# A change to a kernel

A Trainium2 kernel in raw Bass. Each change is traced through the code before it is run; then its result is given, and at the end why.

## The inputs

From the reference program:

~~~python
D_MODEL = 1024
BATCH = 1
SEQ = 1024
DEPTH = 2
CHUNK = 64
Q_BLOCK = 128
HEAD_DIM = 64
EPS = 1e-5
NEG = -1e30
A_HEADS = 4
A_V_DIM = 2 * HEAD_DIM
B_HEADS = 4
B_KV_HEADS = 2
B_GROUP = B_HEADS // B_KV_HEADS
B_WINDOW = 128
B_WIN_CHUNKS = B_WINDOW // CHUNK
C_HEADS = 4
N_ALIBI = A_HEADS + B_HEADS
D_MIX = A_HEADS * A_V_DIM + B_HEADS * HEAD_DIM + C_HEADS * HEAD_DIM
D_FF = 4 * D_MODEL
SPLIT_SIZES = (
    A_HEADS * 2 * HEAD_DIM,
    A_HEADS * 2 * HEAD_DIM,
    A_HEADS * A_V_DIM,
    B_HEADS * HEAD_DIM,
    B_KV_HEADS * HEAD_DIM,
    B_KV_HEADS * HEAD_DIM,
    C_HEADS * HEAD_DIM,
    C_HEADS * HEAD_DIM,
    C_HEADS * HEAD_DIM,
    C_HEADS,
)
D_IN = sum(SPLIT_SIZES)
kernel_name = "hybrid_diff_swa_sink_fox_block"
_drawn_inputs = setup_inputs
def setup_inputs(seed: int = 0) -> dict:
    key = jax.random.key(seed)
    ks = jax.random.split(key, 13)
    nrm = jax.random.normal
    f32 = jnp.float32
    x = nrm(ks[0], (BATCH, SEQ, D_MODEL), f32)
    w_in = nrm(ks[1], (DEPTH, D_MODEL, D_IN), f32) * D_MODEL ** -0.5
    a_lambda = 0.1 * nrm(ks[2], (DEPTH, 4, HEAD_DIM), f32)
    a_subln = 1.0 + 0.02 * nrm(ks[3], (DEPTH, A_V_DIM), f32)
    b_sinks = 0.5 * nrm(ks[4], (DEPTH, B_HEADS), f32)
    c_fbias = 3.0 + 0.5 * nrm(ks[5], (DEPTH, C_HEADS), f32)
    w_out = nrm(ks[6], (DEPTH, D_MIX, D_MODEL), f32) * D_MIX ** -0.5
    g_mix = 1.0 + 0.02 * nrm(ks[7], (DEPTH, D_MODEL), f32)
    g_mlp = 1.0 + 0.02 * nrm(ks[8], (DEPTH, D_MODEL), f32)
    w_up = nrm(ks[9], (DEPTH, D_MODEL, D_FF), f32) * D_MODEL ** -0.5
    w_down = nrm(ks[10], (DEPTH, D_FF, D_MODEL), f32) * D_FF ** -0.5
    g_final = 1.0 + 0.02 * nrm(ks[11], (D_MODEL,), f32)
    return {"x": x, "w_in": w_in, "a_lambda": a_lambda, "a_subln": a_subln, "b_sinks": b_sinks,
            "c_fbias": c_fbias, "w_out": w_out, "g_mix": g_mix, "g_mlp": g_mlp,
            "w_up": w_up, "w_down": w_down, "g_final": g_final}
def setup_inputs(seed=0):
    import zlib
    import numpy as np
    out = dict(_drawn_inputs(seed))
    spreads = {}
    factors = {'a_subln': 4.618, 'b_sinks': 37.517, 'g_final': 23.147, 'c_fbias': 22.976, 'g_mlp': 4.792}
    for name, (base, spread) in spreads.items():
        noise = np.random.default_rng([zlib.crc32(name.encode()), seed]).standard_normal(out[name].shape)
        drawn = base * np.exp(spread * noise) if base else spread * noise
        out[name] = __import__('jax').numpy.asarray(drawn.astype(out[name].dtype))
    for name, factor in factors.items():
        out[name] = (out[name] * factor).astype(out[name].dtype)
    return out
~~~

## The kernel

This version passes the check below. Parts that the changes do not touch are left out, as marked.

~~~python
import math
from contextlib import ExitStack
import numpy as np
import concourse.bass as bass
from concourse import mybir
F32 = mybir.dt.float32
F32R = mybir.dt.float32r
ALU = mybir.AluOpType
ACT = mybir.ActivationFunctionType
AX = mybir.AxisListType
P = 128
BANK = 512
KB = 1024
def hybrid_encoder(nc, x, w_in, a_lambda, a_subln, b_sinks, c_fbias, w_out, g_mix, g_mlp,
                   w_up, w_down, g_final, out):
    _, S, D = x.shape
    DEPTH = w_in.shape[0]
    HD = a_lambda.shape[2]
    AH, BH, CH = 4, b_sinks.shape[1], c_fbias.shape[1]
# ... lines 20 to 23 left out
    NC = D // P
    NQ = S // P
    GROUPS = F // D
    assert (S, D, HD, F) == (1024, 1024, 64, 4096) and NC == 8 and NQ == 8
    PAIRS = 8
    SPLIT = 1 + 3 * (PAIRS - 1) + 1
    NPART = SPLIT - 1
    NOUT = NC
    NSLAB = SPLIT + NOUT + GROUPS * 2 * NC
    OFF_AK = AH * 2 * HD
    OFF_AV = 2 * OFF_AK
    OFF_BQ = OFF_AV + AH * 2 * HD
# ... lines 36 to 52 left out
    CREDIT = 2
    SLOPE_A = [2.0 ** (-8.0 * (2 * h + 1) / (AH + BH)) for h in range(AH)]
    SLOPE_B = [2.0 ** (-8.0 * (2 * h + 2) / (AH + BH)) for h in range(BH)]
# ... lines 56 to 62 left out
    class Run:
        def __init__(self, groups, parity):
# ... lines 65 to 74 left out
            at = 0
# ... lines 76 to 111 left out
    x_rows = x[0].rearrange("(b p) d -> p b d", p=P)
    out_rows = out[0].rearrange("(b p) d -> p b d", p=P)
    x_saved = nc.dram_tensor("x_saved", (P, NC * S), F32, kind="Internal").ap()
    with ExitStack() as ctx:
        def sem(name):
            return ctx.enter_context(nc.semaphore(name))
        base = (nc.sbuf_base + 31) // 32 * 32
        def place(name, shape, offset, dtype=F32):
            return nc.alloc_sbuf_tensor_at(name, shape, dtype, offset=base + offset)
        W_AT, H_AT, PART_AT, PROBS_AT, PT_AT = 0, 20 * KB, 84 * KB, 132 * KB, 148 * KB
        TMP_AT, RMS_AT, GATE_AT, X_AT, T_AT = 156 * KB, 160 * KB, 164 * KB, 168 * KB, 200 * KB
        w_raw = place("w_raw", [P, NC, P], W_AT)
        w_hi = place("w_hi", [P, 2, NC, P], W_AT + 4 * KB, F32R)
        w_lo = place("w_lo", [P, 2, NC, P], W_AT + 12 * KB, F32R)
        h_hi = place("h_hi", [P, NC, S], H_AT, F32R)
        h_lo = place("h_lo", [P, NC, S], H_AT + 32 * KB, F32R)
        q_hi = place("q_hi", [P, 2, S], PART_AT, F32R)
        q_lo = place("q_lo", [P, 2, S], PART_AT + 8 * KB, F32R)
        k_hi = place("k_hi", [P, 2, S], PART_AT + 16 * KB, F32R)
        k_lo = place("k_lo", [P, 2, S], PART_AT + 24 * KB, F32R)
        v_parts = place("v_parts", [P, 2, NQ, 2, P], PART_AT + 32 * KB, F32R)
        probs = place("probs", [P, 4, S], PROBS_AT)
        pt_hi = place("pt_hi", [P, NQ, P], PT_AT, F32R)
        pt_lo = place("pt_lo", [P, NQ, P], PT_AT + 4 * KB, F32R)
        mix_hi = place("mix_hi", [P, NC, S], PART_AT, F32R)
        mix_lo = place("mix_lo", [P, NC, S], PART_AT + 32 * KB, F32R)
        u_hi = place("u_hi", [P, NC, S], PART_AT, F32R)
# ... lines 139 to 152 stand in the diff
        def small(name, shape, dtype=F32):
            t = place(name, shape, cursor[0], dtype)
            cursor[0] += (4 * int(np.prod(shape[1:])) + 31) // 32 * 32
            assert base + cursor[0] <= nc.sbuf_usable_end
            return t
        ident = small("ident", [P, P])
        ones = small("ones", [P, 1])
        far = small("far", [P, S])
        near = small("near", [P, 2 * P])
        causal = small("causal", [P, P])
        NPAR = (2 * DEPTH + 1) * NC
        param = small("param", [P, 64])
        mix_gain = small("mix_gain", [P, DEPTH * NC])
        q_scale = small("q_scale", [P, PAIRS])
        slope = small("slope", [P, 16])
        neg_slope = small("neg_slope", [P, 16])
        sink_raw = small("sink_raw", [P, DEPTH * BH])
        sink = small("sink", [P, DEPTH * 4])
        neg_lam = small("neg_lam", [P, DEPTH])
# ... lines 172 to 177 stand in the diff
        sink_exp = small("sink_exp", [P, 8])
        inv_sum = small("inv_sum", [P, 8])
        lam_ratio = small("lam_ratio", [P, 8])
        o_sq = small("o_sq", [P, AH * NQ])
        o_inv = small("o_inv", [P, AH * NQ])
        o_sq_now = small("o_sq_now", [P, 2 * NQ])
        slope_now = small("slope_now", [P, 4])
        wait_slot = small("wait_slot", [P, 1])
        cum_q = small("cum_q", [P, NQ * CH])
        par_raw = place("par_raw", [64, P], TMP_AT)
        ps = [ctx.enter_context(nc.psum_tensor(f"ps{i}", [P, 2 * BANK], F32)) for i in range(4)]
        w_loaded = sem("w_loaded")
        w_hi_done = sem("w_hi_done")
        w_split = sem("w_split")
        slab_done = sem("slab_done")
        evacuated = sem("evacuated")
        x_loaded = [sem(f"x_loaded{i}") for i in range(4)]
        x_turned = sem("x_turned")
        x_ready = sem("x_ready")
        squared = sem("squared")
        sq_added = sem("sq_added")
        h_hi_done = sem("h_hi_done")
        h_split = sem("h_split")
        ss_done = sem("ss_done")
        rms_done = sem("rms_done")
# ... lines 203 to 216 left out
        cum_out = sem("cum_out")
        scored = sem("scored")
        scores_read = sem("scores_read")
# ... lines 220 to 228 left out
        pt_split = sem("pt_split")
# ... lines 230 to 238 left out
        mix_split = sem("mix_split")
        setup_pool = sem("setup_pool")
        setup_dve = sem("setup_dve")
        setup_act = sem("setup_act")
        setup_pe = sem("setup_pe")
        par_loaded = sem("par_loaded")
        bc_loaded = sem("bc_loaded")
        out_done = sem("out_done")
        block = ctx.enter_context(nc.Block())
        def w_dram(matrix, l):
            return matrix[l].rearrange("(c p) n -> p c n", p=P)
        def slab_no(region, m, j):
            return 2 * m + j + (SPLIT if region else 0)
        def ring_free(region, m, j):
            if region and isinstance(m, int) and m == 0:
                return SPLIT + CREDIT
# ... lines 255 to 264 stand in the diff
                for g in (g_mix, g_mlp):
                    sp.dma_start(par_raw[r:r + NC, :], g[l].rearrange("(c p) -> c p", p=P)).then_inc(par_loaded, 16)
                    r += NC
# ... lines 268 to 277 stand in the diff
                    sp.dma_start(dst, src).then_inc(w_loaded, 16)
# ... lines 279 to 285 stand in the diff
                    if c0 is None:
                        at = OFF_BQ + (HD if s == SPLIT - 1 else 0)
                        parts = [(w_raw[:, :, g * HD:(g + 1) * HD],
                                  win[:, :, at + 2 * HD * g:at + 2 * HD * g + HD]) for g in range(2)]
# ... lines 290 to 297 stand in the diff
                    load_proj(s)
                wo = w_dram(w_out, l).rearrange("p c (m j n) -> m j p c n", j=2, n=P)
                for j in range(2):
                    load(l, SPLIT + j, halves(wo[0, j]))
                half = NC // 2
                for i in range(2):
                    sp.wait_ge(y_turned, NC * l + half * (i + 1))
                    sp.dma_start(xt[:, half * i:half * (i + 1)].rearrange("p c s -> p (c s)"),
                                 x_saved[:, half * S * i:half * S * (i + 1)]).then_inc(x_back[i], 16)
                with sp.Fori(1, NOUT // 2) as m:
                    for j in range(2):
                        load(l, slab_no(1, m, j), halves(wo[m, j]))
# ... lines 310 to 318 left out
            for i in range(4):
                w = D // 4
                sp.wait_ge(rows_done, 2 * (i + 1))
                sp.dma_start(out_rows[:, :, i * w:(i + 1) * w], rows[:, :, i * w:(i + 1) * w]).then_inc(out_done, 16)
            sp.wait_ge(out_done, 4 * 16)
        @block.gpsimd
        def _(pool):
            pool.memset(par_raw[:], 0.0).then_inc(setup_pool, 1)
            pool.memset(ident[:], 0.0).then_inc(setup_pool, 1)
            pool.memset(causal[:], 0.0).then_inc(setup_pool, 1)
            pool.iota(far[:], [[-1, S]], base=S - P, channel_multiplier=1,
                      allow_small_or_imprecise_dtypes=True).then_inc(setup_pool, 1)
            pool.iota(near[:], [[-1, 2 * P]], base=P, channel_multiplier=1,
                      allow_small_or_imprecise_dtypes=True).then_inc(setup_pool, 1)
            pool.wait_ge(setup_pool, 5)
            pool.affine_select(out=ident[:], in_=ident[:], compare_op=ALU.not_equal, fill=1.0, base=0,
                               pattern=[[-1, P]], channel_multiplier=1).then_inc(setup_pool, 1)
            pool.affine_select(out=causal[:], in_=causal[:], compare_op=ALU.is_ge, fill=NEG, base=0,
                               pattern=[[-1, P]], channel_multiplier=1).then_inc(setup_pool, 1)
            def add_squares(n0, c, slot):
                pool.wait_ge(squared, n0 + (c + 1))
                if isinstance(c, int) and c == 0:
                    nc.gpsimd.tensor_tensor(sq_sum[:], ring[slot][:], ones[:, 0:1].to_broadcast([P, S]),
                                            ALU.mult).then_inc(sq_added, 1)
                else:
                    pool.wait_ge(sq_added, n0 + (c + CREDIT))
                    nc.gpsimd.tensor_tensor(sq_sum[:], sq_sum[:], ring[slot][:], ALU.add).then_inc(sq_added, 1)
# ... lines 346 to 354 stand in the diff
                    nc.gpsimd.tensor_tensor(o, o, o_inv[:, n * NQ:(n + 1) * NQ].unsqueeze(2).to_broadcast([P, NQ, P]),
                                            ALU.mult).then_inc(o_scaled, 1)
                norm_squares(2 * NC * l + NC)
                norm_squares(2 * NC * l + 2 * NC)
        @block.scalar
        def _(act):
            def split_w(l, region, m, j):
                act.wait_ge(w_loaded, 32 * NSLAB * l + 32 * slab_no(region, m, j) + 32)
                act.wait_ge(slab_done, NSLAB * l + ring_free(region, m, j))
                nc.scalar.activation(w_hi[:, j], w_raw[:], ACT.Copy).then_inc(w_hi_done, 1)
            def prepare(n0, gain, c, slot):
                act.wait_ge(sq_added, n0 + c + 1)
                nc.scalar.activation(ring[slot][:], xt[:, c], ACT.Square).then_inc(squared, 1)
# ... lines 368 to 386 stand in the diff
                    nc.scalar.activation(w_hi[:, j], w_raw[:], ACT.Copy).then_inc(w_hi_done, 1)
# ... lines 388 to 399 stand in the diff
                g_in, g_tmp = cum[96:P], gate_tmp[96:P]
                bias = param[96:P, bass.ds(l + (NPAR + DEPTH), 1)]
                nc.scalar.activation(g_tmp, g_in, ACT.Abs, bias=bias)
                act.drain()
# ... lines 404 to 409 stand in the diff
                part_high(2, k_hi[:, 0])
                def spread_out(head, n, p):
                    act.wait_ge(cum_ps, 5 * l + n)
                    nc.scalar.activation(o_out[:, B0 + head % 2], ps[p][:], ACT.Copy, scale=-1.0).then_inc(cum_out, 1)
                act.wait_ge(x_spilled, 16 * l + 16)
                spread_out(0, 1, 3)
                act.wait_ge(cum_ps, 5 * l + 2)
                nc.scalar.activation(cum_q[:].rearrange("p (b h) -> p b h", h=CH),
                                     ps[2][:, 0:NQ * 32].rearrange("p (b h) -> p b h", h=32)[:, :, 32 - CH:32],
                                     ACT.Copy).then_inc(cum_out, 1)
                split_proj(5, 1)
                spread_out(1, 3, 2)
                def values_high(pair, slot):
                    act.wait_ge(v_turned, (PAIRS - 1) * l + pair + 1)
                    nc.scalar.activation(v_parts[:, slot, :, 0], ps[1][:].rearrange("p (b d) -> p b d", d=P),
                                         ACT.Copy).then_inc(part_hi, 1)
                values_high(0, 0)
                def forget_bias(t, run, s0):
# ... lines 428 to 433 left out
                    nc.scalar.activation(probs[:, t % 4, 0:i * P], o_out[:, B0 + j, 0:i * P], ACT.Identity,
                                         bias=cum_q[:, i * CH + h:i * CH + h + 1]).then_inc(bias_done, 1)
                def probs_hi(s0, t, b0, blocks, wide):
                    if wide is not None:
                        act.wait_ge(first_turned, WIDE * l + wide + 1)
                        nc.scalar.activation(pt_hi[:, 0:NQ // 2], ps[2][:, 0:BANK].rearrange("p (b q) -> p b q", q=P),
                                             ACT.Copy).then_inc(first_hi, 1)
                        b0, blocks = NQ // 2, blocks - NQ // 2
                    act.wait_ge(turned, s0 + (t + 1 + CREDIT))
                    nc.scalar.activation(pt_hi[:, b0:b0 + blocks],
                                         ps[2][:, b0 * P:(b0 + blocks) * P].rearrange("p (b q) -> p b q", q=P),
                                         ACT.Copy).then_inc(pt_hi_done, 1)
                def store_o(s0, t, pair, grp, i, j, n):
                    act.wait_ge(o_summed, s0 + (t + 1))
                    sums = BANK * (t % 2) + 2 * P
                    if grp == "B":
                        for k in range(2):
                            at = i * P + (pair - B0) * HD
# ... lines 452 to 457 left out
                    at = i * P + (0 if j is None else HD * j)
                    o = ps[3][:, sums:sums + w]
                    inv = inv_sum[:, n % 8:n % 8 + 1]
                    if j is None:
                        nc.scalar.activation(ps[3][:, sums + P:sums + 2 * P], o, ACT.Square, scale=inv,
                                             accum_out=o_sq_now[:, t:t + 1])
                    nc.scalar.activation(o_out[:, pair, at:at + w], o, ACT.Copy, scale=inv).then_inc(o_stored, 1)
                def exponentials(m0, n, width, sl, sink_at=None):
                    act.wait_ge(max_done, m0 + (n + 1))
                    e = nc.scalar.activation(probs[:, n % 4, 0:width], probs[:, n % 4, 0:width], ACT.Exp,
                                             bias=neg_max[:, n % 8:n % 8 + 1], scale=sl,
                                             accum_out=row_sum[:, n % 8:n % 8 + 1])
                    if sink_at is not None:
                        e = nc.scalar.activation(sink_exp[:, n % 8:n % 8 + 1], sink[:, bass.ds(sink_at, 1)], ACT.Exp,
                                                 bias=neg_max[:, n % 8:n % 8 + 1], scale=sl)
                    e.then_inc(exp_done, 1)
                def attend(run, s0, m0, w0, pair0, slab0):
                    if run is RUN_C or run is RUN_CB:
                        forget_bias(0, run, s0)
                    for t in range(run.n + 2):
# ... lines 478 to 482 left out
                        def exp_of(k):
# ... lines 484 to 488 left out
                            else:
                                at = 2 * (pair0 + pp) + k + (j or 0)
# ... lines 491 to 528 left out
                for n, c in enumerate(MIX_CHUNK):
                    act.wait_ge(y_turned, NC * l + n + 1)
                    nc.scalar.activation(mix_hi[:, c], ps[2 + n % 2][:], ACT.Copy,
                                         scale=mix_gain[:, bass.ds(NC * l + c, 1)]).then_inc(mix_hi_done, 1)
                def prepared(n0, gain, m_slab, m, j, n_slab):
                    act.wait_ge(evacuated, NSLAB * l + n_slab + (1 + CREDIT))
# ... lines 535 to 539 left out
                def hidden(g, m, j):
                    act.wait_ge(evacuated, NSLAB * l + slab_no(1, NC * g + m + NC // 2, j) + (1 + CREDIT))
                    nc.scalar.activation(ring[j][:], ring[j][:], ACT.Square)
                    act.drain()
                    nc.scalar.activation(u_hi[:, 2 * m + j], ring[j][:], ACT.Copy).then_inc(relu_sq, 1)
# ... lines 545 to 574 left out
                down(GROUPS - 1, NC // 2 - 1, True)
            for c in range(NC):
                if c == 0:
                    act.wait_ge(evacuated, NSLAB * DEPTH + CREDIT)
                    act.wait_ge(sq_added, 2 * NC * DEPTH + NC)
                    nc.scalar.activation(ring[1][:], xt[:, NC - 1], ACT.Square).then_inc(squared, 1)
                if c == 4:
                    root_mean_square(2 * DEPTH + 1)
                if c >= 2:
                    act.wait_ge(y_turned, NC * DEPTH + c - 1)
                nc.scalar.activation(turn_in[c % 2], xt[:, c], ACT.Copy,
                                     scale=param[:, 2 * DEPTH * NC + c:2 * DEPTH * NC + c + 1]).then_inc(y_ready, 1)
# ... lines 587 to 592 stand in the diff
                for j, s in enumerate((s_lo, s_hi)):
                    V.memset(slope[:, 2 * q + j:2 * q + j + 1], s)
                    V.memset(neg_slope[:, 2 * q + j:2 * q + j + 1], -s)
                    V.memset(q_scale[j * HD:(j + 1) * HD, q:q + 1], HD ** -0.5 / s)
            V.memset(mix_gain[:], 1.0)
            dve.wait_ge(setup_pool, 5)
            for t in (far, near):
                V.scalar_tensor_tensor(out=t[:], in0=t[:], scalar=-1.0, in1=t[:], op0=ALU.mult, op1=ALU.min)
            V.drain()
            for t, w in ((far, S), (near, 2 * P)):
# ... lines 603 to 642 stand in the diff
            def result(l, region, m, j):
                dve.wait_ge(slab_done, NSLAB * l + slab_no(region, m, j) + (1 + CREDIT))
                return ps[j][:]
            def h_low(n0, gain, c):
                dve.wait_ge(h_hi_done, n0 + c + 1)
                V.scalar_tensor_tensor(out=h_lo[:, c], in0=xt[:, c], scalar=param[:, bass.ds(gain, 1)],
                                       in1=h_hi[:, c].bitcast(F32), op0=ALU.mult, op1=ALU.subtract).then_inc(h_split, 1)
            def invert_rms(n):
                dve.wait_ge(rms_done, n)
# ... lines 652 to 661 stand in the diff
                def part_low(s, lo, hi, src):
                    dve.wait_ge(part_hi, NPART * l + s)
                    V.tensor_tensor(lo, src, hi.bitcast(F32), ALU.subtract).then_inc(split_done, 1)
                def evacuate(s, pair, kind, p):
                    dve.wait_ge(slab_done, NSLAB * l + s + (1 + CREDIT))
                    if kind:
                        dve.wait_ge(split_done, NPART * l + (s - 1))
                    if kind == 0:
                        e = V.scalar_tensor_tensor(out=part[:], in0=ps[p][:], scalar=q_scale[:, bass.ds(pair, 1)],
                                                   in1=inv_rms[:], op0=ALU.mult, op1=ALU.mult)
                    else:
                        e = V.tensor_tensor(part[:], ps[p][:], inv_rms[:], ALU.mult)
# ... lines 674 to 682 stand in the diff
                dve.wait_ge(slab_done, NSLAB * l + 1 + CREDIT)
                V.tensor_tensor(cum[96:P], ps[0][96:P], inv_rms[96:P], ALU.mult).then_inc(evacuated, 1)
                dve.wait_ge(gate_log, l + 1)
                g_in, g_tmp = cum[96:P], gate_tmp[96:P]
                V.tensor_scalar(g_in, g_in, param[96:P, bass.ds(l + (NPAR + DEPTH), 1)], 0.0, ALU.add, ALU.min)
                V.drain()
                V.tensor_tensor(g_tmp, g_in, g_tmp, ALU.subtract)
# ... lines 690 to 695 stand in the diff
                evacuate(2, 0, 1, 0)
                split_proj(4, 0)
                part_low(2, k_lo[:, 0], k_hi[:, 0], part[:])
                evacuate(3, 0, 2, 1)
                split_proj(5, 1)
                values_low(3, 0)
                def probs_lo(s0, t, b0, blocks, wide):
                    if wide is not None:
                        dve.wait_ge(first_hi, WIDE * l + wide + 1)
                        V.tensor_tensor(pt_lo[:, 0:NQ // 2], ps[2][:, 0:BANK].rearrange("p (b q) -> p b q", q=P),
                                        pt_hi[:, 0:NQ // 2].bitcast(F32), ALU.subtract).then_inc(first_split, 1)
                        b0, blocks = NQ // 2, blocks - NQ // 2
                    dve.wait_ge(pt_hi_done, s0 + (t + 1))
                    V.tensor_tensor(pt_lo[:, b0:b0 + blocks],
                                    ps[2][:, b0 * P:(b0 + blocks) * P].rearrange("p (b q) -> p b q", q=P),
                                    pt_hi[:, b0:b0 + blocks].bitcast(F32), ALU.subtract).then_inc(pt_split, 1)
                def biased_max(s0, m0, t, back, n, width, bias, sc, sink_at=None, p0=0):
# ... lines 713 to 715 left out
                    at = n % 8
                    V.tensor_tensor_reduce(out=probs[:, n % 4, 0:width], in0=ps[0][:, p0:p0 + width], in1=bias, scale=1.0,
                                           scalar=-3e38, op0=ALU.add, op1=ALU.max, accum_out=row_max[:, at:at + 1])\
                        .then_inc(scores_read, 1)
                    V.drain()
# ... lines 721 to 727 left out
                def combine(m0, n, width):
# ... lines 729 to 731 left out
                    V.drain()
                    V.tensor_scalar(lam_ratio[:, c:c + 1], inv_sum[:, c + 1:c + 2], row_sum[:, c:c + 1],
                                    neg_lam[:, bass.ds(l, 1)], ALU.mult, ALU.mult)
                    V.drain()
                    V.scalar_tensor_tensor(out=probs[:, s, 0:width], in0=probs[:, s + 1, 0:width],
                                           scalar=lam_ratio[:, c:c + 1], in1=probs[:, s, 0:width],
                                           op0=ALU.mult, op1=ALU.add).then_inc(combined, 1)
                def invert_sum(m0, n, maps, with_sink):
                    dve.wait_ge(exp_done, m0 + (n + maps))
                    c = slice(n % 8, n % 8 + maps)
                    if with_sink:
                        V.tensor_tensor(row_sum[:, c], row_sum[:, c], sink_exp[:, c], ALU.add)
                        V.drain()
                    V.reciprocal(inv_sum[:, c], row_sum[:, c]).then_inc(combined, 1)
                def sum_values(s0, t, grp):
                    dve.wait_ge(pv_done, s0 + (t + 1))
                    maps, w = (2 if grp == "B" else 1), (P if grp == "A" else HD)
                    at = BANK * (t % 2)
# ... lines 750 to 752 left out
                def attend(run, s0, m0, w0, pair0, slab0):
                    for t in range(run.n + 2):
# ... lines 755 to 757 left out
                        def max_of(k):
# ... lines 759 to 763 left out
                            elif grp == "B":
                                at = 2 * (pair0 + pp) + k
# ... lines 766 to 853 left out
                def down(g, m, last):
                    for j in range(2):
# ... lines 856 to 858 left out
                        if last and not (isinstance(m, int) and j == 1):
                            dve.wait_ge(h_hi_done, 2 * NC * l + 2 * m + (2 * NC + j + 1))
                            V.scalar_tensor_tensor(out=h_lo[:, 2 * m + j], in0=xt[:, 2 * m + j],
                                                   scalar=param[:, bass.ds(2 * NC * l + 2 * m + (2 * NC + j), 1)],
                                                   in1=h_hi[:, 2 * m + j].bitcast(F32), op0=ALU.mult,
                                                   op1=ALU.subtract).then_inc(h_split, 1)
# ... lines 865 to 879 left out
            V.drain()
            for c in range(NC):
                dve.wait_ge(y_turned, NC * DEPTH + c + 1)
                V.tensor_tensor(rows[:, :, c * P:(c + 1) * P], ps[FINAL_PS[c % 3]][:].rearrange("p (b d) -> p b d", d=P),
                                rms_col[:].unsqueeze(2).to_broadcast([P, NQ, P]), ALU.mult).then_inc(rows_done, 1)
        @block.tensor
        def _(pe):
            def products(region, m, j, l, hi, lo, ready, count, between=None):
                pe.wait_ge(w_split, NSLAB * l + slab_no(region, m, j) + (1 + CREDIT))
                pe.wait_ge(evacuated, NSLAB * l + ring_free(region, m, j))
# ... lines 890 to 900 left out
            def turn(src, dst, count, done):
                for b in range(count):
                    tr = nc.tensor.transpose(dst[:, b * P:(b + 1) * P], src[:, b * P:(b + 1) * P], ident[:])
                tr.then_inc(done, 1)
            def sum_squares(n):
                pe.wait_ge(sq_added, NC * n + (NC + CREDIT))
                for b in range(NQ):
                    mm = nc.tensor.matmul(ps[2][:, b:b + 1], sq_sum[:, b * P:(b + 1) * P], ones[:], start=True, stop=True)
                mm.then_inc(ss_done, 1)
            def spread_rms(n):
                pe.wait_ge(rms_inverted, n)
                for b in range(NQ):
                    mm = nc.tensor.matmul(ps[2][:, b * P:(b + 1) * P], rms_col[:, b:b + 1].to_broadcast([P, P]), ident[:],
                                          start=True, stop=True)
                mm.then_inc(rms_spread, 1)
            pe.sem_inc(slab_done, CREDIT)
# ... lines 917 to 933 stand in the diff
                        for t in range(S // BANK):
                            mm = nc.tensor.matmul(ps[p][:, bass.ts(t, BANK)], w[:, j, c], h[:, c, bass.ts(t, BANK)],
                                                  start=(c == 0 and n == 0), stop=(c == NC - 1 and n == 2))
                    if c == NC - 1:
                        mm.then_inc(slab_done, 1)
                def project(s):
                    pe.wait_ge(w_split, NSLAB * l + s + (1 + CREDIT))
                    pe.wait_ge(evacuated, NSLAB * l + s - 1 + CREDIT)
                    if s:
                        pe.wait_ge(h_split, h_count)
                    for c in range(NC):
                        if s == 1 and c == NC // 2:
                            spread_rms(2 * l + 1)
                        if s == 0:
                            pe.wait_ge(h_split, 2 * NC * l + c + 1)
                        piece(s, s % 2, s % 2, c)
                def spread(head, p):
                    pick = ident[96:P, F_ROW + head:F_ROW + head + 1].to_broadcast([32, P])
                    for t in range(S // BANK):
# ... lines 953 to 961 stand in the diff
                spread(0, 3)
                for b in range(NQ):
                    tr = nc.tensor.transpose(ps[2][:, b * 32:(b + 1) * 32], cum[96:P, b * P:(b + 1) * P],
                                             ident[96:P, 96:P])
                tr.then_inc(cum_ps, 1)
                project(3)
                pe.wait_ge(cum_out, 5 * l + 2)
                spread(1, 2)
                pe.wait_ge(evacuated, NSLAB * l + (4 + CREDIT))
                turn(part, ps[1], NQ, v_turned)
                def scores(m0, n, qs, ks, i, j, k0, width, p0, read):
                    pe.wait_ge(scores_read, m0 + (read + CREDIT))
# ... lines 974 to 981 left out
                def turn_probs(s0, t, slots, b0, blocks, early, ready, count):
                    pe.wait_ge(ready, count)
                    pe.wait_ge(pt_split, s0 + (t + (0 if early else 1)))
                    for k, slot in enumerate(slots):
                        for b in range(blocks):
                            at = (b0 + k * blocks + b) * P
                            tr = nc.tensor.transpose(ps[2][:, at:at + P], probs[:, slot, b * P:(b + 1) * P], ident[:])
                            if blocks > NQ // 2 and b == NQ // 2 - 1:
                                tr.then_inc(first_turned, 1)
                    tr.then_inc(turned, 1)
                def values(s0, t, slot, b0, k0, blocks, cols, wide):
                    if wide is None:
                        pe.wait_ge(pt_split, s0 + (t + 2))
# ... lines 995 to 997 left out
                    at = BANK * (t % 2)
                    for k, (e0, e1) in enumerate(cols):
                        w = e1 - e0
                        o = ps[3][:, at:at + 2 * w]
                        for b in range(blocks):
                            if b == NQ // 2:
                                pe.wait_ge(pt_split, s0 + (t + 2))
# ... lines 1005 to 1155 left out
~~~

## The check

Each version is built for the chip and then run in the instruction-level simulator with its race detector on. The run must end, and the outputs must be finite and agree with the reference within bounds. A version can fail by a data race, a semaphore race, a deadlock, NaN or inf, wrong values, a read of memory that it has not written, or a refusal by the build. The simulator fills memory that was never written with NaN and refuses most reads of bytes that still belong to an earlier tile.

## Change 1, to the kernel above

~~~diff
--- before.py
+++ after.py
@@ -139,14 +139,15 @@
         u_lo = place("u_lo", [P, NC, S], PART_AT + 32 * KB, F32R)
         rows = place("rows", [P, NQ, D], PART_AT)
         ring = [place("ring0", [P, S], PT_AT), place("ring1", [P, S], PT_AT + 4 * KB)]
+        first_sq = place("first_sq", [P, NQ, S], PART_AT + 32 * KB)
         turn_in = [probs[:, 0], probs[:, 1]]
         gate_tmp = place("gate_tmp", [P, S], PT_AT)
         sq_sum = place("sq_sum", [P, S], TMP_AT)
         part = place("part", [P, S], TMP_AT)
         inv_rms = place("inv_rms", [P, S], RMS_AT)
         cum = place("cum", [P, S], GATE_AT)
-        lam_raw = place("lam_raw", [P, DEPTH * 4 * HD], GATE_AT)
-        lam_prod_place = place("lam_prod", [P, DEPTH * 2 * HD], RMS_AT)
+        lam_raw = place("lam_raw", [P, DEPTH * 4 * HD], PT_AT + 4 * KB)
+        lam_prod_place = place("lam_prod", [P, DEPTH * 2 * HD], PT_AT + 6 * KB)
         o_out = place("o_out", [P, PAIRS, S], X_AT)
         xt = place("xt", [P, NC, S], X_AT)
         cursor = [T_AT]
@@ -172,6 +173,7 @@
         lam_dot = small("lam_dot", [P, DEPTH * 2])
         eps = small("eps", [P, 1])
         rms_col = small("rms_col", [P, NQ])
+        row_sq = small("row_sq", [P, NQ])
         row_max = small("row_max", [P, 8])
         neg_max = small("neg_max", [P, 8])
         row_sum = small("row_sum", [P, 8])
@@ -255,10 +257,7 @@
             return slab_no(region, m, j) - 1 + CREDIT
         @block.sync
         def _(sp):
-            def load_x(i):
-                w = D // 4
-                sp.dma_start(rows[:, :, i * w:(i + 1) * w], x_rows[:, :, i * w:(i + 1) * w]).then_inc(x_loaded[i], 16)
-            load_x(0)
+            sp.dma_start(rows[:, :, 0:D // 4], x_rows[:, :, 0:D // 4]).then_inc(x_loaded[0], 16)
             sp.wait_ge(setup_pool, 1)
             r = 0
             for l in range(DEPTH):
@@ -268,10 +267,6 @@
             sp.dma_start(par_raw[r:r + NC, :], g_final.rearrange("(c p) -> c p", p=P)).then_inc(par_loaded, 16)
             sp.dma_start(par_raw[NPAR:NPAR + DEPTH, :], a_subln).then_inc(par_loaded, 16)
             sp.dma_start(par_raw[NPAR + DEPTH:NPAR + 2 * DEPTH, F_ROW:P], c_fbias).then_inc(par_loaded, 16)
-            sp.dma_start(lam_raw[:], a_lambda.rearrange("(o l) k d -> o (l k d)", o=1).to_broadcast([P, DEPTH * 4 * HD])).then_inc(bc_loaded, 16)
-            sp.dma_start(sink_raw[:], b_sinks.rearrange("(o l) h -> o (l h)", o=1).to_broadcast([P, DEPTH * BH])).then_inc(bc_loaded, 16)
-            for i in range(1, 4):
-                load_x(i)
             def load(l, s, parts):
                 sp.wait_ge(w_split, NSLAB * l + s + CREDIT)
                 for dst, src in parts:
@@ -279,7 +274,7 @@
             def halves(src):
                 h = NC // 2
                 return [(w_raw[:, h:NC], src[:, h:NC]), (w_raw[:, 0:h], src[:, 0:h])]
-            with sp.Fori(0, DEPTH) as l:
+            for l in range(DEPTH):
                 win = w_dram(w_in, l)
                 def load_proj(s):
                     c0 = PROJ_COLS[s]
@@ -290,8 +285,11 @@
                     else:
                         parts = halves(win[:, :, c0:c0 + P])
                     load(l, s, parts)
-                for s in range(2):
-                    load_proj(s)
+                load_proj(0)
+                if l == 0:
+                    sp.dma_start(lam_raw[:], a_lambda.rearrange("(o l) k d -> o (l k d)", o=1).to_broadcast([P, DEPTH * 4 * HD])).then_inc(bc_loaded, 16)
+                    sp.dma_start(sink_raw[:], b_sinks.rearrange("(o l) h -> o (l h)", o=1).to_broadcast([P, DEPTH * BH])).then_inc(bc_loaded, 16)
+                load_proj(1)
                 sp.wait_ge(h_split, 2 * NC * l + NC)
                 sp.dma_start(x_saved, xt[:].rearrange("p c s -> p (c s)")).then_inc(x_spilled, 16)
                 for s in range(2, SPLIT):
@@ -346,9 +344,8 @@
             def norm_squares(n0):
                 for c in range(NC):
                     add_squares(n0, c, c % 2)
-            pool.sem_inc(sq_added, CREDIT)
-            norm_squares(0)
-            with pool.Fori(0, DEPTH) as l:
+            pool.sem_inc(sq_added, NC + CREDIT)
+            for l in range(DEPTH):
                 pool.wait_ge(o_inv_done, l + 1)
                 for n in range(AH):
                     o = o_out[:, n].rearrange("p (b e) -> p b e", e=P)
@@ -368,19 +365,33 @@
                 nc.scalar.activation(h_hi[:, c], xt[:, c], ACT.Copy,
                                      scale=param[:, bass.ds(gain, 1)]).then_inc(h_hi_done, 1)
             def root_mean_square(n):
-                act.wait_ge(ss_done, n)
+                act.wait_ge(ss_done, n - 1)
                 nc.scalar.activation(rms_col[:], ps[2][:, 0:NQ], ACT.Sqrt, bias=eps[:, 0:1], scale=1.0 / D)\
                     .then_inc(rms_done, 1)
             def rms_to_rows(n):
                 act.wait_ge(rms_spread, n)
                 nc.scalar.activation(inv_rms[:], ps[2][:], ACT.Copy).then_inc(rms_out, 1)
+            for i in range(1, 4):
+                w = D // 4
+                act.dma_start(rows[:, :, i * w:(i + 1) * w], x_rows[:, :, i * w:(i + 1) * w]).then_inc(x_loaded[i], 16)
             act.sem_inc(o_stored, CREDIT)
-            act.wait_ge(setup_dve, 1)
-            nc.scalar.activation(lam_dot[:], lam_dot[:], ACT.Exp).then_inc(setup_act, 1)
-            for c in range(NC - 1):
+            act.sem_inc(squared, NC)
+            def first_squares(b):
+                if b == 0:
+                    for i in range(4):
+                        act.wait_ge(x_loaded[i], 16)
+                nc.scalar.activation(first_sq[:, b], rows[:, b], ACT.Square, accum_out=row_sq[:, b:b + 1])
+            for c in range(NC):
                 act.wait_ge(x_ready, c + 1)
-                prepare(0, c, c, c % 2)
-            with act.Fori(0, DEPTH) as l:
+                nc.scalar.activation(h_hi[:, c], xt[:, c], ACT.Copy, scale=param[:, c:c + 1]).then_inc(h_hi_done, 1)
+                if c in (0, 3):
+                    act.wait_ge(w_loaded, 64 if c else 32)
+                    nc.scalar.activation(w_hi[:, c // 3], w_raw[:], ACT.Copy).then_inc(w_hi_done, 1)
+                if c >= NC // 2:
+                    for b in range(2):
+                        first_squares(2 * (c - NC // 2) + b)
+            act.drain()
+            for l in range(DEPTH):
                 def split_proj(s, j):
                     act.wait_ge(w_loaded, 32 * NSLAB * l + 32 * s + 32)
                     act.wait_ge(slab_done, NSLAB * l + s - 1 + CREDIT)
@@ -388,12 +399,15 @@
                 def part_high(s, dst):
                     act.wait_ge(evacuated, NSLAB * l + s + (1 + CREDIT))
                     nc.scalar.activation(dst, part[:], ACT.Copy).then_inc(part_hi, 1)
-                split_proj(0, 0)
-                act.wait_ge(x_ready, NC)
-                act.wait_ge(evacuated, NSLAB * l + CREDIT)
-                prepare(2 * NC * l, 2 * NC * l + NC - 1, NC - 1, 1)
-                split_proj(1, 1)
-                root_mean_square(2 * l + 1)
+                if l:
+                    split_proj(0, 0)
+                    act.wait_ge(evacuated, NSLAB * l + CREDIT)
+                    prepare(2 * NC * l, 2 * NC * l + NC - 1, NC - 1, 1)
+                    split_proj(1, 1)
+                    root_mean_square(2 * l + 1)
+                else:
+                    nc.scalar.activation(rms_col[:], row_sq[:], ACT.Sqrt, bias=eps[:, 0:1], scale=1.0 / D)\
+                        .then_inc(rms_done, 1)
                 split_proj(2, 0)
                 rms_to_rows(2 * l + 1)
                 act.wait_ge(evacuated, NSLAB * l + (1 + CREDIT))
@@ -404,6 +418,9 @@
                 nc.scalar.activation(g_tmp, g_tmp, ACT.Exp, scale=-1.0)
                 act.drain()
                 nc.scalar.activation(g_tmp, g_tmp, ACT.Ln, bias=1.0).then_inc(gate_log, 1)
+                if l == 0:
+                    act.wait_ge(setup_dve, 1)
+                    nc.scalar.activation(lam_dot[:], lam_dot[:], ACT.Exp).then_inc(setup_act, 1)
                 split_proj(3, 1)
                 part_high(1, q_hi[:, 0])
                 split_proj(4, 0)
@@ -587,6 +604,11 @@
         @block.vector
         def _(dve):
             V = nc.vector
+            dve.sem_inc(w_split, CREDIT)
+            dve.sem_inc(evacuated, CREDIT)
+            dve.sem_inc(scores_read, CREDIT)
+            dve.sem_inc(pt_split, 1)
+            dve.sem_inc(mix_split, CREDIT)
             V.memset(ones[:], 1.0)
             V.memset(eps[:], EPS)
             for q, (s_lo, s_hi) in enumerate(SLOPES):
@@ -603,40 +625,9 @@
                 V.memset(t[0:CHUNK, w - CHUNK:w], NEG)
             V.memset(near[:, 0:CHUNK], NEG)
             V.memset(near[CHUNK:P, CHUNK:P], NEG)
-            dve.wait_ge(bc_loaded, 32)
-            lam4 = lam_raw[:].rearrange("p (a k d) -> p a k d", k=2, d=HD)
-            lam_prod = lam_prod_place[:].rearrange("p (a d) -> p a d", d=HD)
-            V.tensor_tensor(lam_prod, lam4[:, :, 0], lam4[:, :, 1], ALU.mult)
+            dve.wait_ge(setup_pe, 1)
+            V.tensor_copy(param[:], ps[1][:, 0:64])
             V.drain()
-            V.tensor_reduce(lam_dot[:], lam_prod, AX.X, ALU.add).then_inc(setup_dve, 1)
-            for l in range(DEPTH):
-                for p in range(2):
-                    for j in range(2):
-                        at = 4 * l + 2 * p + j
-                        h = 2 * j + p
-                        V.tensor_scalar(sink[:, at:at + 1], sink_raw[:, l * BH + h:l * BH + h + 1], 1.0 / SLOPE_B[h],
-                                        None, ALU.mult)
-            dve.wait_ge(setup_act, 1)
-            for l in range(DEPTH):
-                lam_init = 0.8 - 0.6 * math.exp(-0.3 * l)
-                V.tensor_tensor(neg_lam[:, l:l + 1], lam_dot[:, 2 * l + 1:2 * l + 2], lam_dot[:, 2 * l:2 * l + 1],
-                                ALU.subtract)
-                V.drain()
-                V.tensor_scalar(neg_lam[:, l:l + 1], neg_lam[:, l:l + 1], -lam_init, None, ALU.add)
-            dve.wait_ge(setup_pe, 1)
-            V.tensor_copy(param[:], ps[3][:, 0:64])
-            V.drain()
-            for l in range(DEPTH):
-                lam_init = 0.8 - 0.6 * math.exp(-0.3 * l)
-                for c in range(AH):
-                    V.tensor_scalar(mix_gain[:, l * NC + c:l * NC + c + 1], param[:, NPAR + l:NPAR + l + 1],
-                                    1.0 - lam_init, None, ALU.mult)
-            V.drain()
-            dve.sem_inc(w_split, CREDIT)
-            dve.sem_inc(evacuated, CREDIT)
-            dve.sem_inc(scores_read, CREDIT)
-            dve.sem_inc(pt_split, 1)
-            dve.sem_inc(mix_split, CREDIT)
             def split_w(l, region, m, j):
                 dve.wait_ge(w_hi_done, NSLAB * l + slab_no(region, m, j) + 1)
                 V.tensor_tensor(w_lo[:, j], w_raw[:], w_hi[:, j].bitcast(F32), ALU.subtract).then_inc(w_split, 1)
@@ -652,10 +643,14 @@
                 V.reciprocal(rms_col[:], rms_col[:]).then_inc(rms_inverted, 1)
             for c in range(NC):
                 dve.wait_ge(x_turned, c + 1)
-                V.tensor_copy(xt[:, c], ps[c % 2][:]).then_inc(x_ready, 1)
+                V.tensor_copy(xt[:, c], ps[2 + c % 2][:]).then_inc(x_ready, 1)
                 if c:
                     h_low(0, c - 1, c - 1)
-            with dve.Fori(0, DEPTH) as l:
+                if c in (1, 4):
+                    dve.wait_ge(w_hi_done, 1 + c // 4)
+                    V.tensor_tensor(w_lo[:, c // 4], w_raw[:], w_hi[:, c // 4].bitcast(F32), ALU.subtract).then_inc(w_split, 1)
+            h_low(0, NC - 1, NC - 1)
+            for l in range(DEPTH):
                 def split_proj(s, j):
                     dve.wait_ge(w_hi_done, NSLAB * l + s + 1)
                     V.tensor_tensor(w_lo[:, j], w_raw[:], w_hi[:, j].bitcast(F32), ALU.subtract).then_inc(w_split, 1)
@@ -674,9 +669,10 @@
                     e.then_inc(evacuated, 1)
                 def values_low(s, slot):
                     part_low(s, v_parts[:, slot, :, 1], v_parts[:, slot, :, 0], ps[1][:].rearrange("p (b d) -> p b d", d=P))
-                split_proj(0, 0)
-                h_low(2 * NC * l, 2 * NC * l + NC - 1, NC - 1)
-                split_proj(1, 1)
+                if l:
+                    split_proj(0, 0)
+                    h_low(2 * NC * l, 2 * NC * l + NC - 1, NC - 1)
+                    split_proj(1, 1)
                 invert_rms(2 * l + 1)
                 split_proj(2, 0)
                 dve.wait_ge(rms_out, 2 * l + 1)
@@ -690,6 +686,34 @@
                 V.drain()
                 V.tensor_tensor_scan(g_in, ones[96:P, 0:1].to_broadcast([32, S]), g_tmp, 0.0, ALU.mult, ALU.add)\
                     .then_inc(cum_ready, 1)
+                if l == 0:
+                    dve.wait_ge(bc_loaded, 32)
+                    lam4 = lam_raw[:].rearrange("p (a k d) -> p a k d", k=2, d=HD)
+                    lam_prod = lam_prod_place[:].rearrange("p (a d) -> p a d", d=HD)
+                    V.tensor_tensor(lam_prod, lam4[:, :, 0], lam4[:, :, 1], ALU.mult)
+                    V.drain()
+                    V.tensor_reduce(lam_dot[:], lam_prod, AX.X, ALU.add).then_inc(setup_dve, 1)
+                    for n in range(DEPTH):
+                        for p in range(2):
+                            for j in range(2):
+                                at = 4 * n + 2 * p + j
+                                h = 2 * j + p
+                                V.tensor_scalar(sink[:, at:at + 1], sink_raw[:, n * BH + h:n * BH + h + 1], 1.0 / SLOPE_B[h],
+                                                None, ALU.mult)
+                    dve.wait_ge(setup_act, 1)
+                    for n in range(DEPTH):
+                        lam_init = 0.8 - 0.6 * math.exp(-0.3 * n)
+                        V.tensor_tensor(neg_lam[:, n:n + 1], lam_dot[:, 2 * n + 1:2 * n + 2], lam_dot[:, 2 * n:2 * n + 1],
+                                        ALU.subtract)
+                        V.drain()
+                        V.tensor_scalar(neg_lam[:, n:n + 1], neg_lam[:, n:n + 1], -lam_init, None, ALU.add)
+                    V.drain()
+                    for n in range(DEPTH):
+                        lam_init = 0.8 - 0.6 * math.exp(-0.3 * n)
+                        for c in range(AH):
+                            V.tensor_scalar(mix_gain[:, n * NC + c:n * NC + c + 1], param[:, NPAR + n:NPAR + n + 1],
+                                            1.0 - lam_init, None, ALU.mult)
+                    V.drain()
                 evacuate(1, 0, 0, 1)
                 split_proj(3, 1)
                 part_low(1, q_lo[:, 0], q_hi[:, 0], part[:])
@@ -917,17 +941,16 @@
             pe.sem_inc(turned, CREDIT)
             pe.wait_ge(setup_pool, 6)
             pe.wait_ge(par_loaded, 16 * (2 * DEPTH + 3))
-            nc.tensor.transpose(ps[3][:, 0:64], par_raw[:], ident[0:64, 0:64]).then_inc(setup_pe, 1)
-            for c in range(NC):
+            nc.tensor.transpose(ps[1][:, 0:64], par_raw[:], ident[0:64, 0:64]).then_inc(setup_pe, 1)
+            def turn_x(c):
                 if c % 2 == 0:
                     pe.wait_ge(x_loaded[c // 2], 16)
                 if c >= 2:
                     pe.wait_ge(x_ready, c - 1)
                 for b in range(NQ):
-                    tr = nc.tensor.transpose(ps[c % 2][:, b * P:(b + 1) * P], rows[:, b, c * P:(c + 1) * P], ident[:])
+                    tr = nc.tensor.transpose(ps[2 + c % 2][:, b * P:(b + 1) * P], rows[:, b, c * P:(c + 1) * P], ident[:])
                 tr.then_inc(x_turned, 1)
-            pe.wait_ge(x_ready, NC)
-            with pe.Fori(0, DEPTH) as l:
+            for l in range(DEPTH):
                 h_count = 2 * NC * l + NC
                 def piece(s, j, p, c):
                     for n, (w, h) in enumerate(((w_hi, h_hi), (w_hi, h_lo), (w_lo, h_hi))):
@@ -953,9 +976,27 @@
                         mm = nc.tensor.matmul(ps[p][:, bass.ts(t, BANK)], pick, cum[96:P, bass.ts(t, BANK)],
                                               start=True, stop=True)
                     mm.then_inc(cum_ps, 1)
-                project(0)
-                sum_squares(2 * l)
-                project(1)
+                if l == 0:
+                    turn_x(0)
+                    turn_x(1)
+                    for c in range(NC + 3):
+                        if c + 2 < NC:
+                            turn_x(c + 2)
+                        if c < NC:
+                            pe.wait_ge(h_split, c + 1)
+                            if c == 0:
+                                pe.wait_ge(w_split, 1 + CREDIT)
+                            piece(0, 0, 0, c)
+                        if c == NC + 1:
+                            spread_rms(1)
+                        if c >= 3:
+                            if c == 3:
+                                pe.wait_ge(w_split, 2 + CREDIT)
+                            piece(1, 1, 1, c - 3)
+                else:
+                    project(0)
+                    sum_squares(2 * l)
+                    project(1)
                 project(2)
                 pe.wait_ge(cum_ready, l + 1)
                 pe.wait_ge(rms_out, 2 * l + 1)
~~~

### Trace

1. The hunks, in the diff's order:
   - `first_sq` is new at `PART_AT + 32 * KB`. `lam_raw` and `lam_prod` move to `PT_AT + 4 * KB` and `+ 6 * KB`.
   - `row_sq` is a new small tensor of 32 bytes.
   - SP loads only quarter 0 of x. The lambda and sink DMAs move behind `load_proj(0)`, and the loop over `l` is unrolled.
   - Pool drops `norm_squares(0)` and adds NC to its `sq_added` increment.
   - ACT loads x quarters 1 to 3, adds NC to `squared`, squares rows into `row_sq`, and splits slabs 0 and 1 in its prologue. `ss_done` is waited at n - 1, and the lambda Exp moves after `gate_log`.
   - DVE raises its credits first, reads param from `ps[1]`, copies x from `ps[2 + c % 2]`, splits slabs at c = 1 and 4, and does the lambda, sink and mix_gain setup after the scan.
   - PE interleaves x turns (ps[2], ps[3]), slab 0 (ps[0]), slab 1 (ps[1]) and `spread_rms(1)`.

2. Placement. `first_sq` is 8·1024·4 = 32 KiB, 116 to 148 KiB: over v_parts (116–132) and probs (132–148), clear of `rows` (84–116) and of gate_tmp (148–152). `lam_raw` takes 2 KiB at 152, `lam_prod` 1 KiB at 154; part starts at 156. Ring1 and pt_lo share 152–156, but `prepare` into ring1 is now under `if l`, and pt_lo is written by DVE after its own lambda reads. Nothing earlier touches those bytes, so the SP DMA needs no wait.

3. Small space, in bytes: ident 512, ones 32, far 4096, near 1024, causal 512 give 6176. Param 256, mix_gain 64, q_scale 32, slopes 128 give 6656. Six 32-byte tensors up to rms_col give 6848, row_sq 6880, three row tensors 6976, sink_exp/inv_sum/lam_ratio 7072, o_sq, o_inv and o_sq_now 7392, slope_now and wait_slot 7456, cum_q 7584. With 204800 that is 212384. The Trainium skill's SBUF page gives about 208 KiB usable, 212992: 608 bytes remain, less `base`, whose value is not printed. The growth is only 32.

4. Does the start deadlock? PE turns chunks 0 and 1, then at c = 0 turns 2 (`x_ready` >= 1) and waits `h_split` >= 1. DVE copies 0 and 1, then `h_low(0,0)` waits `h_hi_done` 1, which ACT gives after `x_ready` 1. ACT then waits `w_loaded` 32; SP issued slab 0 at `w_split` >= 2, raised by DVE at once. DVE at c = 1 waits `w_hi_done` 1 and raises `w_split` to 3, the value PE waits for as `1 + CREDIT`. It moves.

5. Middle trip. SP loads slab 1 at `w_split` >= 3, so w_raw is overwritten only after w_lo[:, 0] is made. ACT at c = 3 waits 64 and writes `w_hi[:, 1]`; c // 3 gives 1. DVE at c = 4 waits `w_hi_done` 2, and c // 4 gives 1. PE at c = 3 has already turned chunk 5, does piece 3 of slab 0, and waits `w_split` 4. DVE's trip 4 needs `x_turned` 5, `h_hi_done` 4 and `w_hi_done` 2, none of which needs that PE wait to finish. No cycle.

6. Last trips. At c = 7 `h_split` >= 8 needs DVE's `h_low(0, NC - 1, NC - 1)`, placed after the loop with all eight turned. `slab_done` goes 2 to 3. SP's spill also waits 8. At c = 9 `spread_rms(1)` needs `rms_inverted` 1: ACT finishes its squares, drains, writes rms_col; DVE inverts it right after its prologue. ACT's `split_proj(2, 0)` waits `slab_done` 3 and `w_loaded` 96. Slab 1's pieces run 0..7 for c = 3..10, so `slab_done` reaches 4 in order.

7. PSUM. Can turn_x overwrite unread data? Chunk c waits `x_ready` >= c - 1, meaning chunk c - 2 in the same tensor was copied. `spread_rms` writes ps[2] at c = 9, after `h_split` 8, which follows every copy. Param in ps[1][:, 0:64] is copied by DVE before it can raise `w_split` to 4, and piece(1, ...) waits 4. Slabs 0 and 1 sit in different banks from each other and from the turns, so interleaved start flags clear nothing of the other. `spread(0, 3)` follows chunk 7's copy.

8. Are the counts still the later ones? `sq_added` starts at 10, the old 2 + 8. `squared` gets 8 from the sequencer. For n0 = 8, Pool waits 9, which only a real square gives. `sum_squares(1)` waits 18. `ss_done` loses its first increment, and every `root_mean_square(n)` waits n - 1: the n = 2 call waits 1. `h_hi_done` and `h_split` get 8 each; `rms_done`, `rms_inverted` and `rms_spread` one each in order; `w_hi_done` gets 2 before slab 2 asks for 3.

9. Is the new norm the same quantity? `rows[:, b]` is [P, D] of position b·128 + p; `accum_out=row_sq[:, b:b + 1]` sums over D. The old form put the same sum at ps[2][p, b]. D = S = 1024, so the `first_sq` shape fits. ACT waits all four `x_loaded` at b = 0, and `act.drain()` stands between the accumulators and the Sqrt. Eps is memset by DVE before its drains and before `x_ready`.

10. Could ACT's scratch or row reads race? DVE's first writes into part buffers or probs follow `invert_rms`, which waits `rms_done`, issued behind `act.drain()`. ACT's own v_parts and q_hi writes follow that drain too. PE's row reads precede slab_done 3, which DVE and ACT wait before any part write. par_raw's PE read precedes DVE's part write through `setup_pe`.

11. Moved lambda setup. DVE waits `bc_loaded` 32, reduces, raises `setup_dve`; ACT has raised `gate_log` and waits there, then raises `setup_act`. DVE waits for it before reading lam_dot. ACT needs nothing else of DVE in between, and SP's DMAs were issued before slab 1. PE's `project(2)` has its `w_split` 5 already. neg_lam and mix_gain are drained between writes; their consumers come in attention and mixing. Mix_gain's memset is many drains old.

12. Removed waits: ACT's `x_ready` NC is met by c = 7 of the prologue; PE's is covered by `h_split` 8. Pool's first read of ones and ring follows `squared` 9 from ACT, behind DVE. The early `evacuated` credit serves waits of at most CREDIT. xt's overwrite by o_out waits `x_spilled`, and the spill waits `h_split` 8. ACT's squares read rows, not xt.

13. Unrolling: `bass.ds(gain, 1)` and `w_in[l]` take a plain integer. The new inner DVE loops use n, not l, so later closures keep their layer. Some loop bodies are left out and cannot be checked here.

14. Weighing: no cycle, no short count and no unordered pair turned up. The riskiest new access is the 32 KiB `first_sq` write over v_parts and probs, closed by `act.drain()` before `rms_done` and `dve.wait_ge(rms_done, n)`. What remains is the unprinted base and bodies. The forecast is a pass.

Verdict before the run: it passes the check (chance of passing: 86 in 100).

### Result

The version failed with a data race.

~~~text
RaceCondition: Single-core race (core 0)
READ(causal_83) without proper synchronization with prior op WRITE(causal_83) which is Pool instruction #12, but this READ is only synchronized with Pool instructions through #11.
Prior Instruction I-575 :  PL TensorScalarAffineSelect out=[dt.float32@causal_83_set:[[128, 128], [1, 128]]] in=[R[Pool_val_-246811958_576], dt.float32@causal_83_set:[[128, 128], [1, 128]]] base=0 pattern=[[-1, 128]] channel_multiplier=1 compare_op=AluOpType.is_ge fill_value=nan  update:S[setup_pool]++1
Current Instruction I-4502 : DVE TensorScalarPtr wait:S[cum_out]>=3 out=[dt.float32@probs_59_set:[[4096, 128], [1, 128]]] in=[dt.float32@o_out_77_set+6144:[[8192, 128], [1, 128]], dt.float32@cum_q_107_set:[[32, 128], [1, 1]], dt.float32@causal_83_set:[[128, 128], [1, 128]]] op0=AluOpType.add reverse0=False op1=AluOpType.add reverse1=False apply_transpose=False is_tensor_scalar_addr=False is_scalar_tensor_tensor=True is_tensor_tensor_scan=False negate_second_output=False 
~~~

## Trying a fix

The message pairs Pool's `causal` affine_select (I-575, Pool #12) with a DVE read of `causal` (I-4502, waiting `cum_out` >= 3). DVE is ordered only through Pool #11. In the code, `setup_pool` counts five fills, then `ident` as 6 and `causal` as 7. DVE waits 5 itself and gets 6 through `setup_pe`, because PE waits `setup_pool` 6. Nothing printed waits 7. Before, `norm_squares(0)` followed `causal` on Pool, and `sq_added` carried that order to ACT and PE, then through the norm to DVE. The change that replaces it with `pool.sem_inc(sq_added, NC + CREDIT)` removes that order. A repair can make the reader wait for count 7. Doing so at PE covers PE, DVE through `setup_pe`, and ACT through `x_ready`, even where a left-out line reads `causal`.

~~~diff
--- before.py
+++ after.py
@@ -940,5 +940,5 @@
             pe.sem_inc(slab_done, CREDIT)
             pe.sem_inc(turned, CREDIT)
-            pe.wait_ge(setup_pool, 6)
+            pe.wait_ge(setup_pool, 7)
             pe.wait_ge(par_loaded, 16 * (2 * DEPTH + 3))
             nc.tensor.transpose(ps[1][:, 0:64], par_raw[:], ident[0:64, 0:64]).then_inc(setup_pe, 1)
~~~

Seven increments are printed on `setup_pool`, and Pool waits only for the first five of them, so count 7 is reached and cannot deadlock. PE's param transpose then follows `causal`, and DVE waits `setup_pe` before anything in the layers. No space or later count changes. The remaining risk is another ordering that `norm_squares(0)` supplied, in a left-out body or in layer 1, which this first race hid; the printed counts show none. Chance of passing: 88 in 100.

The patched version passed the check.

The run confirms that `pe.wait_ge(setup_pool, 7)` closes the reported race and that no second fault showed in the check; the patched version was not run on a chip. It cures the fault: every engine behind PE's first transpose now follows the last mask write. PE's first transposes, which do not read `causal`, now also wait for that write. The line that makes the reported read is among those left out; its operands and its wait are known from the message alone. The rest of the change stays.

## Why change 1 failed

The rule comes from the message: a read must be synchronized with the prior write. Before the change, ACT's `act.wait_ge(sq_added, n0 + c + 1)` at c = 2 needed 3, one above the credit of 2. That took a completion of Pool work issued behind the mask, and `h_hi_done` carried it to DVE.

On a chip the Trainium skill calls unsynchronized access a real hazard. Pool issues this write early and the read comes much later, so whether it would read stale bytes is not settled (not run).

The trace in hindsight. Step 12 went wrong. For the removed Pool block it asked only who feeds Pool's next reads: "Pool's first read of ones and ring follows `squared` 9 from ACT, behind DVE." Step 8 likewise checked the `sq_added` totals and treated matching values as enough. Neither asked which earlier Pool writes the eight real increments had published to other engines. `causal` appears only in step 3, as a byte count, and no step asks how its write is ordered before DVE's read.

The printed waits on `setup_pool` ask for 1, 5 and 6, out of seven increments, and the `sq_added` credit here proves no completion of the `causal` write. With these facts step 14's "no unordered pair turned up" does not hold. The byte totals of step 3 and the counts of steps 4 to 8 recount correctly. The patched version changes one of those waits and leaves the counts alone.

To carry over. When a change removes an engine's work whose increments others wait for, whether or not a credit replaces them, list that engine's earlier writes, here the masks from setup. Then find for each reader a remaining wait, its own or one passed on by another engine, that cannot be met before that write, or work ordered behind it, has completed.
